# A change to a kernel

A Trainium2 kernel in raw Bass. Each change is traced through the code before it is run; then its result is given, and at the end why.

## The inputs

From the reference program:

~~~python
D_MODEL = 1024
BATCH = 1
SEQ = 256
DEPTH = 2
GRID_W = 64
CTX_LEN = 256
N_EVEN = (DEPTH + 1) // 2
N_ODD = DEPTH // 2
MIX_WIDTH = D_MODEL
DA_HEADS = 4
DA_DK = 64
DA_DV = 2 * DA_DK
MLA_HEADS = 4
MLA_NOPE = 128
MLA_ROPE = 64
MLA_V = 128
MLA_Q_LORA = 256
MLA_KV_LORA = 128
EV_IN = 3 * DA_HEADS * 2 * DA_DK + MLA_Q_LORA + MLA_KV_LORA + MLA_ROPE
NA_HEADS = 16
NA_DH = 64
NA_KH = 8
NA_KW = 16
D_FF = -(-8 * D_MODEL // (3 * 256)) * 256
ROPE_THETA = 10000.0
Q_BLOCK = 128
EPS = 1e-6
NEG_INF = -1e30
CHUNK = 64
PE_DIM = 256
M_HEADS = 4
M_DK = 256
M_DV = 256
M_QK = M_HEADS * M_DK
M_V = M_HEADS * M_DV
CONV_K = 4
R_HEADS = 4
R_DK = 256
R_DV = 512
R_QK = R_HEADS * R_DK
R_V = R_HEADS * R_DV
ROPE_BASE = 10000.0
D_FF_2 = 4 * D_MODEL
IN_SIZES = (M_QK, M_QK, M_V, M_V, M_HEADS, M_HEADS, R_QK, R_QK, R_V, R_V, D_MODEL, D_MODEL)
N_IN = M_QK * 2 + M_V * 2 + M_HEADS * 2 + R_QK * 2 + R_V * 2 + D_MODEL * 2
F_GATE_OFFSET = M_QK * 2 + M_V * 2 + M_HEADS
def setup_inputs(seed=0):
    out = dict(first_inputs(seed))
    for name, value in second_inputs(seed + 1).items():
        if name != "x":
            out[name + "_2"] = value
    return out
def setup_inputs(seed=0):
    import zlib
    import numpy as np
    out = dict(_drawn_inputs(seed))
    spreads = {}
    factors = {'da_q_g': 5.784,
     'da_k_g': 5.042,
     'da_lq1': 200.0,
     'da_lk1': 3.212,
     'da_lq2': 3.305,
     'mla_q_a_g': 8.0,
     'mla_kv_a_g': 5.48,
     'mla_q_g': 8.0,
     'mla_k_g': 8.0,
     'mla_kr_g': 8.0,
     'na_q_g': 8.0,
     'na_k_g': 8.0,
     'na_rpb': 5.832,
     'conv_b_2': 8.0,
     'm_norm_g_2': 3.234,
     'r_norm_g_2': 3.182,
     'b_ff2_2': 3.392,
     'norm3_g_2': 21.02,
     'b_ff1_2': 3.148}
    for name, (base, spread) in spreads.items():
        noise = np.random.default_rng([zlib.crc32(name.encode()), seed]).standard_normal(out[name].shape)
        drawn = base * np.exp(spread * noise) if base else spread * noise
        out[name] = __import__('jax').numpy.asarray(drawn.astype(out[name].dtype))
    for name, factor in factors.items():
        out[name] = (out[name] * factor).astype(out[name].dtype)
    return out
~~~

## The kernel

This version passes the check below. Parts that the changes do not touch are left out, as marked.

~~~python
import itertools
from contextlib import ExitStack
import numpy as np
import concourse.bass as bass
from concourse import mybir
ALU = mybir.AluOpType
ACT = mybir.ActivationFunctionType
F32 = mybir.dt.float32
F32R = mybir.dt.float32r
AX_X = mybir.AxisListType.X
P = 128
D = 1024
KD = D // P
# ... lines 14 to 29 left out
NC_ = 512
# ... lines 31 to 39 stand in the diff
EV_C = 448
MOD_BANKS = 2
EARLY_TABS = 264
# ... lines 43 to 48 stand in the diff
ROWS = [("da_q_g", 64), ("da_k_g", 64), ("lq", 128), ("lk", 128), ("da_out_g", 128), ("mla_q_a_g", 256),
# ... lines 50 to 53 left out
    at, out = 0, {}
# ... lines 55 to 89 left out
    def now(self, *step, by=1):
        self.count += by
        self.plan[(self.name, step)] = self.count
        return self.sem, by
    def after(self, *step):
        return self.sem, self.plan.get((self.name, step), 1)
# ... lines 96 to 103 left out
        for _ in range(2 if m < 3 else 1):
# ... lines 105 to 146 left out
def build_program(nc, plan, ins, out):
    x_d, ctx_d, chunks_d, cols_d, rows_d, tabs_d, modb_d, rel_d, brows_d, bgate_d, wgate_d, nrows_d, pT_d = ins
    ctx = ExitStack()
    with ctx:
        def sb(name, shape):
            return ctx.enter_context(nc.sbuf_tensor(name, shape, F32))
        def ev(name):
            return Event(ctx.enter_context(nc.semaphore(name)), name, plan)
# ... lines 155 to 168 left out
        wlo_, _ = place("w_lo", RING * CHUNK, F32R, raw_at)
        whi_, _ = place("w_hi", HI_RING * CHUNK, F32R)
        xboth_, xhi_at = place("x_hi_lo", 8192, F32R)
        xhi_, xlo_, xlo_at = xboth_[:, 0:4096], xboth_[:, 4096:8192], xhi_at + 4096
        free_a, _ = place("free_a", 4096, F32, xhi_at)
        free_b, _ = place("free_b", 4096, F32, xlo_at)
# ... lines 175 to 177 left out
        xnr_, _ = place("xn_r", 4 * D, F32R, xn_at)
        G, g_at = place("G", 4096)
        G_r, _ = place("G_r", 4096, F32R, g_at)
        SCR, scr_at = place("SCR", 2048)
        SCR_r, _ = place("SCR_r", 2048, F32R, scr_at)
# ... lines 183 to 192 left out
        modc = [bias_[:, l * 96:l * 96 + 96].rearrange("p (k c) -> p k c", c=2) for l in range(2)]
# ... lines 194 to 199 left out
        BIGR, _ = place("BIGR", n_big, F32R, big_at)
        ring = raw_[:, :].rearrange("p (s n) -> p s n", s=RING)
        w_hi = whi_[:, :].rearrange("p (s n) -> p s n", s=HI_RING)
        w_lo = wlo_[:, :].rearrange("p (s n) -> p s n", s=RING)
        PS = ctx.enter_context(nc.psum_tensor("PS", [P, 8, 512], F32))
        def col(name):
            return colt[:, cs[name][0]:cs[name][1]]
# ... lines 207 to 213 left out
        hT = {4: pair_of((xhi_, xlo_), 512, KD), 2: pair_of((xhi_, xlo_), 256, KD)}
# ... lines 215 to 221 left out
        big = lambda a, n: BIG[:, a:a + n]
# ... lines 223 to 239 left out
        mod_row_bufs = [SCR[:, :], big(8192, 2048)]
# ... lines 241 to 277 left out
        ident_in = ev("ident_in")
# ... lines 279 to 284 stand in the diff
        out_done = ev("out_done")
        vec_chain, act_chain = ev("vec_chain"), ev("act_chain")
        projected = ev("projected")
# ... lines 288 to 291 left out
        turned = ev("turned")
        copied_v, copied_s = ev("copied_v"), ev("copied_s")
# ... lines 294 to 296 left out
        scaled, full_ready, mods_ready = ev("scaled"), ev("full_ready"), ev("mods_ready")
        cond_ready, mod_rows, mod_turned = ev("cond_ready"), ev("mod_rows"), ev("mod_turned")
# ... lines 299 to 308 left out
                                                                ev("gate_turned"), ev("gate_cols"))
# ... lines 310 to 315 stand in the diff
            plan_ = {}
            def add(key, nb, tiles, dst, width=P, kind="plain"):
# ... lines 318 to 336 left out
        def turn_bank(key, b):
# ... lines 338 to 341 left out
            if key == "y0":
# ... lines 343 to 350 stand in the diff
            return col(key[0])[:, key[1] * 8 + k:key[1] * 8 + k + 1]
# ... lines 352 to 362 left out
        def _(pe):
            reader = {}
            state = {"c": 0, "b": 0, "m": 0, "unturned": None}
# ... lines 366 to 370 left out
            def take_raw(st, l):
# ... lines 372 to 379 stand in the diff
                plan.setdefault(("first chunk", st, l), c)
# ... lines 381 to 387 stand in the diff
                mm.then_inc(*projected.now(st, l, j, g))
                plan[("last chunk", st, l, j)] = c
# ... lines 390 to 393 left out
                return pe.matmul(o, lhs[1], rhs[0], start=False, stop=stop, **more)
# ... lines 395 to 401 stand in the diff
                        plan[("bias", state["c"])] = state["b"]
                        state["b"] += 1
                    for kg in deep:
                        if need and j == n0:
                            pe.wait_ge(*need(kg))
                        c, w = take_chunk(st, l)
                        by_tile = tiles_of and j == n0 and kg == 0
                        if by_tile:
                            claim(*(b for g in range(groups) for b in (2 * (g % 2), 2 * (g % 2) + 1)))
                            for kt in range(KC):
# ... lines 412 to 417 stand in the diff
                        for g in range(0 if by_tile else groups):
                            pair = (j * groups + g) % 2 if side is None else side
                            if kg == 0:
                                claim(2 * pair, 2 * pair + 1)
                            for t in range(2):
                                for kt in range(KC * kg, min(KC * kg + KC, k_tiles)):
                                    mm = product(PS[:, 2 * pair + t, 0:width], lhs(kt, 2 * g + t),
                                                 [a[:, kt - KC * kg, 0:width] for a in w], kt == 0, kt == k_tiles - 1)
                            if kg == (k_tiles - 1) // KC:
                                ends(mm, c, st, l, j, g)
                                reader[2 * pair] = reader[2 * pair + 1] = freed.after(st, l, j, g)
                            elif g == groups - 1:
                                mm.then_inc(*projected.now(("chunk", c)))
                        used(c)
                        if between:
                            between(kg)
            def project_feat(st, l, n, rhs, freed, width=256, k_tiles=KD, n0=0, need=None, between=None, tiles_of=None,
                             crossed=False, side=None, deep=None):
                per, deep = 512 // width, deep or range(-(-k_tiles // KC))
                steps = [(n0 + i, kg) for kg in deep for i in range(2)] if crossed else []
                steps += [(j, kg) for j in range(n0 + 2 * crossed, n0 + n) for kg in deep]
                for j, kg in steps:
# ... lines 440 to 442 left out
                    last = kg == (k_tiles - 1) // KC
# ... lines 444 to 471 left out
            def project_wide(st, n, both, freed, k_tiles=KD, n0=0, need=None, tiles_of=None):
                for j in range(n0, n0 + n):
                    for kg in range(-(-k_tiles // KC)):
# ... lines 475 to 497 left out
                        else:
                            mm.then_inc(*projected.now(("chunk", c)))
# ... lines 500 to 504 left out
            def sum_of_squares(key, tiles, columns=False):
# ... lines 506 to 509 left out
                if columns:
                    for t in range(2):
                        mm = pe.matmul(PS[:, b, n + t:n + t + 1], acc[:, t * P:(t + 1) * P], tab("ones")[:, 0:1],
# ... lines 513 to 525 stand in the diff
            def root_of_parts(key):
                acc, _, sq = sums[2]
# ... lines 528 to 539 left out
            def after_two(key):
                left = [None, key]
                def between(kg):
                    if left and left.pop(0):
                        sum_of_squares(key, 2, True)
                return between
            def at_steps(hooks):
                count = itertools.count()
                def between(kg):
                    hook = hooks.get(next(count))
                    if hook:
                        hook()
                return between
# ... lines 553 to 670 left out
            def mod_turn():
                if state["unturned"] is None:
                    return
                n = state["unturned"]
                state["unturned"] = None
                js = MOD_PACKS[n][1]
# ... lines 677 to 686 stand in the diff
                if seq >= len(MOD_SEQ):
                    mod_turn()
                    return
                state["m"] += 1
                l, j = MOD_SEQ[seq]
                n = next(n for n, (layer, js) in enumerate(MOD_PACKS) if layer == l and j in js)
                i, last = MOD_PACKS[n][1].index(j), len(MOD_PACKS[n][1]) - 1
# ... lines 694 to 700 stand in the diff
                for kt in range(4):
                    mm = pe.matmul(PS[32 * kt:32 * kt + 32, b, :], cond[:, 4 * kg + kt, at:at + 32], w[:, kt, :],
                                   start=first, stop=i == last and kg == 1, skip_group_check=True)
# ... lines 704 to 713 stand in the diff
            def mod_row(kg):
# ... lines 715 to 720 stand in the diff
                    pair = t % 2
                    claim(2 * pair, 2 * pair + 1)
                    for half in range(2):
                        for kt in range(k_tiles):
                            at = kt * 2 * width + half * width
                            mm = product(PS[:, 2 * pair + half, 0:width], tokens(cT)(first + kt, t),
                                         [a[:, 0, at:at + width] for a in w], kt == 0, kt == k_tiles - 1)
# ... lines 728 to 748 stand in the diff
                mod_chunk()
                lora("ukv", 2, 1, 512)
                mod_chunk()
                pe.wait_ge(*pre_turn.after("daq"))
# ... lines 753 to 759 stand in the diff
# ... lines 760 to 781 left out
# ... lines 782 to 788 stand in the diff
# ... lines 789 to 793 left out
                for part, n in enumerate(FF_PARTS[l]):
                    project_feat("ffn_in", l, n, hT[tiles], n0=n0, tiles_of=tiles_of, between=between, width=width,
                                 freed=lambda j, i: (unit_acted if i < first_u else stored).after("ffn_in", l, j, i))
                    last = part == len(FF_PARTS[l]) - 1
# ... lines 798 to 803 left out
# ... lines 804 to 822 stand in the diff
            project_tok("od_kv", 1, 1, KD, tokens(hT[4]), 2, n0=2)
# ... lines 824 to 863 left out
            for l in range(2):
# ... lines 865 to 956 left out
                for b in range(4):
# ... lines 958 to 963 left out
                    mm.then_inc(*projected.now("w_pe", l, 0, b))
# ... lines 965 to 973 left out
        def _(sp):
# ... lines 975 to 994 stand in the diff
                        heads = slice(part * 8, part * 8 + 8)
                        for t in range(TX):
                            for half in range(2):
                                row0 = NA_KH - 1 - (2 * t + half)
                                src = rel_d[:, heads, row0:row0 + NA_ROWS, :].rearrange("q h i c -> q h (i c)")
                                sp.dma_start(v["rel"][part][64 * half:64 * half + 64, t], src
                                             ).then_inc(*rel_in[part].now(by=16))
                for l in range(2):
                    if c == first("mqk", l) + RING:
                        sp.wait_ge(*(x_ready.after("ffn_out", 1, 1, 1) if l == 0 else x_ready.after("pe_g", 0, 1, 1)))
# ... lines 1005 to 1011 stand in the diff
                        sp.wait_ge(*x_ready.after("ffn_out", 1, 1, 1))
                    if b >= 2:
                        sp.wait_ge(*stored.after("bias", b - 2))
                    sp.dma_start(bias_ring[:, b % 2, :], brows_d[b:b + 1, :].partition_broadcast(P)
                                 ).then_inc(*bias_in[b % 2].now(b, by=16))
            for part in range(4):
                sp.wait_ge(*normed.after("out", 2 * part + 1))
                sp.dma_start(out[:, 512 * part:512 * part + 512], xn_[:, 512 * part:512 * part + 512]
                             ).then_inc(*out_done.now(by=16))
            sp.wait_ge(out_done.sem, out_done.count)
        @block.scalar
        def _(act):
# ... lines 1024 to 1026 left out
            chunks = plan["split chunks"]
            place_of = {c: i for i, c in enumerate(chunks)}
            state = {"split": 0}
            def split_to(last):
                while state["split"] < min(last + 1, len(chunks)):
# ... lines 1032 to 1041 stand in the diff
                split_up_to(plan["first chunk", st, l] + AHEAD - 1)
            def split_for(st, l, j):
                split_up_to(plan["last chunk", st, l, j] + AHEAD)
            def copy_turned(key, b0=0, nb=None):
                blocks, tiles, width, dst, kind = copies[key]
                for b in range(b0, b0 + (nb or blocks)):
                    src = PS[:, turn_bank(key, b), 0:tiles * P]
                    if kind in ("plain", "one"):
                        if b % 2 or kind == "one":
                            act.wait_ge(*turned.after(key, b))
                            act.activation(dst(b), src, ACT.Copy).then_inc(*copied_s.now(key, b))
# ... lines 1053 to 1055 left out
            def square(key, tiles, k):
                acc, _, sq = sums[tiles]
# ... lines 1058 to 1081 left out
            def root_mod(key, tiles):
                bank = 0 if key == ("mix", 0) else 7
                act.activation(stat[:, 20:21], eps, ACT.Sqrt)
# ... lines 1085 to 1091 stand in the diff
                    act.wait_ge(*full_ready.after(key, k))
                    act.activation(hT[tiles][0][:, k, :], full[tiles][:, k, :], ACT.Copy).then_inc(*copied_s.now(key, k))
                for k in range(KD):
                    act.wait_ge(*scaled.after(key, k))
                    for w in range(tiles // 2):
                        o = full[tiles][:, k, w * 256:w * 256 + 256]
# ... lines 1098 to 1106 stand in the diff
                act.wait_ge(*sums_ready.after(key))
                link(act.activation(stat[:, 64:64 + n], stat[:, 0:n], ACT.Sqrt, bias=eps, scale=1.0 / d),
                     root_ready, key)
            def attend(at_start, at_step):
                probT = {ph: probsT[ph].rearrange("p (b k) -> p b k", b=2) for ph in ("da", "mla")}
                def exps(ph, u):
                    d = units[ph][u]
                    s, _, _, slot = attention_banks(ph, u)
                    top, total, _ = stat_cols(ph, u)
# ... lines 1116 to 1135 left out
            def attend_pairs():
# ... lines 1137 to 1153 left out
                def copy_out(u):
                    pair, q = us[u]["out"]
                    act.wait_ge(*attended.after("na", u))
                    act.activation(yT_na[0][:, pair, q], PS[:, pair_banks(u)[2], 0:P], ACT.Copy).then_inc(*copied_s.now("na", u))
# ... lines 1158 to 1166 left out
            def modulation(n):
                act.wait_ge(*projected.after("mod", n))
                if n >= 4:
                    act.wait_ge(*mod_turned.after(n - 4))
                act.activation(mod_rows_of(n), PS[:, 5 + n % MOD_BANKS, :], ACT.Copy).then_inc(*mod_rows.now(n))
            def swiglu(l, tiles):
                for j in range(11):
                    if l:
                        split_for("ffn_in", l, j)
                    else:
                        ffn_step(first + 4 + 2 * j + 4 * sum(j >= n for n in (4, 8)))
                    for i in range(1 if l else 2):
                        n = j if l else 2 * j + i
                        if l:
                            if n >= 2:
                                act.wait_ge(*hidden.after("ffn", 1, 2 * n - 3))
                            for a in range(2):
                                o, b = SCR[:, 1024 * a + n % 2 * 512:1024 * a + n % 2 * 512 + 512], 4 * (n % 2) + 2 * a
                                act.wait_ge(*projected.after("ffn_in", 1, j, a))
                                act.activation(o.rearrange("p (s t) -> p s t", s=2), PS[:, b:b + 2, 256:512],
                                               ACT.Copy).then_inc(*copied_s.now("ffn_in", 1, j, a))
# ... lines 1188 to 1191 left out
                        act.wait_ge(*projected.after("ffn_in", l, j, i))
                        if n >= 2:
                            act.wait_ge(*hidden.after("ffn", l, 2 * n - 3 if l else n - 2))
                        act.activation(SCR[:, n % 2 * 512:n % 2 * 512 + 512], PS[:, banks_of(tiles * P, j, i)[0], :],
                                       ACT.Silu).then_inc(*unit_acted.now("ffn_in", l, j, i))
                    if l == 0 and j + 1 in (4, 8):
                        for n in range(2):
                            ffn_step(first + 4 + 2 * (j + 1 + n) + 4 * (j + 1 == 8))
# ... lines 1200 to 1207 stand in the diff
            act.activation(cond[:, :, 2 * (PACK - 1):2 * PACK], col("cond").rearrange("p (k c) -> p k c", c=2),
# ... lines 1209 to 1212 left out
            first_ev = place_of[plan["first chunk", "ev_in", 0]]
# ... lines 1214 to 1220 stand in the diff
            split_to(first_ev + 3)
# ... lines 1222 to 1224 left out
            def square_part(key, j, z, g):
                act.wait_ge(*stored.after("ev_in", 0, j, g))
# ... lines 1227 to 1229 left out
            root(("daq", 0), 16, 64)
# ... lines 1231 to 1237 stand in the diff
            for t in range(4):
                act.wait_ge(*projected.after("uq", 0, t, 0))
                act.activation(q_l0[:, t, :].rearrange("p (s n) -> p s n", s=2), PS[:, 2 * (t % 2):2 * (t % 2) + 2, 0:384],
                               ACT.Copy).then_inc(*stored_s.now("uq", 0, t, 0))
# ... lines 1242 to 1248 left out
            for t in range(4):
                act.wait_ge(*projected.after("ukv", 0, t, 0))
# ... lines 1251 to 1253 left out
                ins.then_inc(*stored_s.now("ukv", 0, t, 0))
# ... lines 1255 to 1261 stand in the diff
            act.wait_ge(*stored_s.after("ukv", 0, 3, 0))
            act.activation(big(4096, 2048), k_l0.rearrange("p t h d -> p (t h d)"), ACT.Square).then_inc(*squared.now("mlak"))
# ... lines 1264 to 1279 left out
            first = place_of[plan["first chunk", "w_out", 0]]
            copy_turned("y0", 6, 2)
            split_to(first + 2)
            for k in range(KD):
                act.wait_ge(*x_ready.after("w_out", 0, k // 4, k % 4))
                square(("ffn", 0), 4, k)
# ... lines 1286 to 1294 stand in the diff
                    split_for("ffn_out", 0, 4 + k // 4)
                act.wait_ge(*x_ready.after("ffn_out", 0, 4 + k // 4, k % 4))
# ... lines 1297 to 1302 stand in the diff
            root("naq", 32, 64)
# ... lines 1304 to 1312 left out
            for k in range(6):
                if k % 4 == 0:
                    split_for("w_out", 1, k // 4)
                if k % 2 == 0:
# ... lines 1317 to 1323 stand in the diff
                               bias=modc[1][:, 24 + k, 0:1]).then_inc(*copied_s.now(("ffn", 1), k))
# ... lines 1325 to 1449 left out
        def _(dve):
# ... lines 1451 to 1453 left out
            chunks = plan["split chunks"]
            place_of = {c: i for i, c in enumerate(chunks)}
            made = [0]
            def lo_to(last):
                while made[0] < min(last + 1, len(chunks)):
                    i = made[0]
# ... lines 1460 to 1466 stand in the diff
                lo_to(max(i for i, n in enumerate(chunks) if n <= c + AHEAD))
            def copy_turned(key, b0=0, nb=None):
                blocks, tiles, width, dst, kind = copies[key]
# ... lines 1470 to 1482 left out
            def add_square(key, tiles, k):
                acc, _, sq = sums[tiles]
# ... lines 1485 to 1495 left out
            def norm_mod(key, tiles, lead=2, mod=None, at_tile=None, ahead=None):
                whos, n = tiles // 2, tiles * P
                bank = 0 if key == ("mix", 0) else 7
                r = PS[:, bank, 0:n].rearrange("p (w t) -> p w t", w=whos)
                dve.wait_ge(*std_ready.after(key))
                link(dve.reciprocal(stat[:, 4:4 + tiles], stat[:, 0:tiles]))
                dve.tensor_tensor(sums[tiles][2][0].rearrange("p (t d) -> p t d", t=tiles),
                                  ident.unsqueeze(1).to_broadcast([P, tiles, P]),
                                  stat[:, 4:4 + tiles].unsqueeze(2).to_broadcast([P, tiles, P]),
                                  ALU.mult).then_inc(*rstd_diag.now(key))
                dve.wait_ge(*rstd_bc.after(key))
                def scale(k):
                    o = full[tiles][:, k, :].rearrange("p (w t) -> p w t", w=whos)
                    dve.tensor_tensor(o, X[:, 0:whos, k, :], r, ALU.mult).then_inc(*scaled.now(key, k))
                def low(k):
                    dve.wait_ge(*copied_s.after(key, k))
                    hi, lo = (a[:, k, :] for a in hT[tiles])
                    dve.tensor_tensor(lo, full[tiles][:, k, :], hi.bitcast(F32), ALU.subtract).then_inc(*copied_v.now(key, k))
                for k in range(lead):
                    scale(k)
                if mod:
                    modulation(*mod)
                if ahead:
                    ahead()
                for k in range(KD):
                    if k + lead < KD:
                        scale(k + lead)
                    low(k)
                    if at_tile:
                        at_tile(k)
# ... lines 1526 to 1674 left out
            def modulation(l, part):
# ... lines 1676 to 1683 stand in the diff
                    m = modc[l][:, 4 * j0:4 * (j0 + n), :]
# ... lines 1685 to 1695 stand in the diff
                tiles = 2 if l else 4
# ... lines 1697 to 1700 left out
                for j in range(2):
                    for i in range(2 if l else 4):
                        bank, slabs = banks_of(tiles * P, j, i)
# ... lines 1704 to 1707 left out
                        dve.wait_ge(*projected.after(st, l, j0 + j, i))
# ... lines 1709 to 1799 left out
# ... lines 1800 to 1806 stand in the diff
# ... lines 1807 to 1863 left out
# ... lines 1864 to 1870 stand in the diff
# ... lines 1871 to 1895 left out
# ... lines 1896 to 1905 stand in the diff
# ... lines 1906 to 1921 left out
            state = {"b": 0}
# ... lines 1923 to 2213 left out
def weight_chunks(w):
    k, n = w.shape
    kg, nb = -(-k // (KC * P)), -(-n // NC_)
    full = np.zeros((kg * KC * P, nb * NC_), w.dtype)
    full[:k, :n] = w
    return full.reshape(kg, KC, P, nb, NC_).transpose(3, 0, 2, 1, 4).reshape(nb * kg, P, CHUNK)
# ... lines 2220 to 2226 left out
def paired(w):
    g, u = w[:, :D_FF], w[:, D_FF:]
    return np.stack([g.reshape(-1, D_FF // 256, 256), u.reshape(-1, D_FF // 256, 256)], 2).reshape(w.shape)
def feature_cols(a):
    return a.reshape(-1, a.shape[-1] // P, P).transpose(2, 0, 1).reshape(P, -1)
def lay_out(i):
    chunks = []
    mod_w = [weight_chunks(i["mod_w"][l]) for l in range(2)]
    mods = [mod_w[l][2 * j + kg][None] for l, j in MOD_SEQ for kg in range(2)]
    def mod_next(n):
        chunks.extend(mods[:n])
        del mods[:n]
    def among(weights, every):
        for n, w in enumerate(weights):
            chunks.append(w[None])
            if n % every == every - 1:
# ... lines 2243 to 2263 stand in the diff
        w, b = i["w_in_2"][l], i["b_in_2"][l]
# ... lines 2265 to 2285 left out
    rows = [i["da_q_g"], i["da_k_g"], i["da_lq1"], i["da_lq2"], i["da_lk1"], i["da_lk2"], i["da_out_g"],
# ... lines 2287 to 2307 left out
    for _ in range(2):
# ... lines 2309 to 2314 left out
~~~

## The check

Each version is built for the chip and then run in the instruction-level simulator with its race detector on. The run must end, and the outputs must be finite and agree with the reference within bounds. A version can fail by a data race, a semaphore race, a deadlock, NaN or inf, wrong values, a read of memory that it has not written, or a refusal by the build. The simulator fills memory that was never written with NaN and refuses most reads of bytes that still belong to an earlier tile. The race detector takes semaphore waits and drains, with what follows from them, as order. Queue order serves between TensorE's matmuls and transposes, except in the row-tile case below; on another engine it does not order a compute instruction's write after an earlier compute instruction's read, whatever the distance. It also counts as data races, when nothing orders them, two engines on one PSUM bank and 32-partition quadrant, reads included; two matmuls from different row tiles of one tiling mode into one bank and quadrant; and two Pool instructions in which different Q7 cores both read or both write the same 16 partitions, the cores being counted from each operand's start partition. A wait on an engine's compute instruction covers its earlier compute instructions. Most reads of SBUF or PSUM bytes last written under another tensor's name are refused, padding included.

## Change 1, to the kernel above

~~~diff
--- before.py
+++ after.py
@@ -31,9 +31,10 @@
 KC = 4
 CHUNK = KC * NC_
 FF_PARTS = ((4, 4, 3), (11,))
-MOD_PARTS = (((0, 1, 2, 3), (4, 5, 6, 7, 10, 11), (8, 9)), (tuple(range(12)),))
-MOD_PACKS = [(0, (0, 1, 2, 3)), (0, (4, 5, 6, 7)), (0, (10, 11)), (0, (8, 9)),
+MOD_PARTS = (((0, 2), (1, 3), (4, 5, 6, 7, 10, 11), (8, 9)), ((0, 1, 2, 3, 4, 5, 6, 7), (8, 9, 10, 11)))
+MOD_PACKS = [(0, (0, 2)), (0, (1, 3)), (0, (4, 5, 6, 7)), (0, (10, 11)), (0, (8, 9)),
              (1, (0, 1, 2, 3)), (1, (4, 5, 6, 7)), (1, (8, 9, 10, 11))]
+LAST_PACK = {(0, 0): 0, (0, 1): 1, (0, 2): 3, (0, 3): 4, (1, 0): 6, (1, 1): 7}
 PACK = 4
 COND_W = 32 + 2 * (PACK - 1)
 MOD_SEQ = [(l, j) for l in range(2) for part in MOD_PARTS[l] for j in part]
@@ -43,6 +44,8 @@
 RING = 4
 HI_RING = 3
 AHEAD = HI_RING - 1
+EARLY = 9
+EARLY_SLOTS = {4: 0, 7: 1, 8: 2}
 REL_W = 2 * GRID_W - 1
 COLS = [("cond", 2 * KD), ("mix_g", 2 * KD), ("ffn_g", 2 * KD), ("n1", 2 * KD), ("n2", 2 * KD), ("n3", 2 * KD),
         ("b_mqk", 32), ("b_rqk", 32), ("conv_w", 128), ("conv_b", 32), ("b_ff1", 64), ("b_ff2", 2 * KD), ("fin_g", KD)]
@@ -279,6 +282,7 @@
         tab_in, x_in, rel_in, wgate_in = ev("tab_in"), ev("x_in"), [ev("rel_in0"), ev("rel_in1")], ev("wgate_in")
         modb_in, nrows_in, pT_in = ev("modb_in"), ev("nrows_in"), ev("pT_in")
         w_in = [ev(f"w_in{i}") for i in range(RING)]
+        early_in = {c: ev(f"early_in{c}") for c in range(EARLY) if c not in EARLY_SLOTS}
         bias_in = [ev(f"bias_in{i}") for i in range(2)]
         hi_ready, lo_ready = ev("hi_ready"), ev("lo_ready")
         shifted, pT_ready, wgate_ready = ev("shifted"), ev("pT_ready"), ev("wgate_ready")
@@ -310,6 +314,17 @@
         u_bc, exp_arg = ev("u_bc"), ev("exp_arg")
         tok_acted, shift_ready = ev("tok_acted"), ev("shift_ready")
         hidden = ev("hidden")
+        def slot_of(c):
+            return (3, 1, 2, 0)[(c - EARLY) % RING] if c >= EARLY else EARLY_SLOTS[c]
+        def held_before(c):
+            return c - RING if c >= EARLY + RING else {EARLY + 1: 7, EARLY + 2: 8, EARLY + 3: 4}.get(c)
+        def raw_of(c):
+            if c < EARLY and c not in EARLY_SLOTS:
+                at = CHUNK * (c - (c > 4))
+                return big(at, CHUNK)
+            return ring[:, slot_of(c), :]
+        def arrival(c):
+            return early_in[c] if c < EARLY and c not in EARLY_SLOTS else w_in[slot_of(c)]
         def gate(l, kind, k, who):
             return modc[l][:, kind * 8 + k, who:who + 1]
         def copy_plan():
@@ -343,8 +358,7 @@
                 return b % 4
             return (4, 5, 0, 1)[b % 4] if key[0] == "ym" else 4 + b % 4
         def mod_rows_of(n):
-            at = (0, 512, 1536)[n] if n < 3 else (n % 4) * 512
-            return mod_row_bufs[0 if n < 3 else 1][:, at:at + 512]
+            return mod_row_bufs[0 if n < 4 else 1][:, n % 4 * 512:n % 4 * 512 + 512]
         def gain_of(key, k):
             if key == "out":
                 return col("fin_g")[:, k:k + 1]
@@ -372,8 +386,8 @@
                 c = state["c"]
                 state["c"] += 1
                 plan.setdefault(("first chunk", st, l), c)
-                pe.wait_ge(*w_in[c % RING].after(c))
-                return c, ring[:, c % RING, :].rearrange("p (k n) -> p k n", k=KC)
+                pe.wait_ge(*arrival(c).after(c))
+                return c, raw_of(c).rearrange("p (k n) -> p k n", k=KC)
             def take_chunk(st, l, k_tiles=KC):
                 c = state["c"]
                 state["c"] += 1
@@ -381,7 +395,7 @@
                 hi_slot = len(split) % HI_RING
                 split.append(c)
                 pe.wait_ge(*lo_ready.after(c))
-                return c, tuple(a.rearrange("p (k n) -> p k n", k=k_tiles) for a in (w_hi[:, hi_slot, :], w_lo[:, c % RING, :]))
+                return c, tuple(a.rearrange("p (k n) -> p k n", k=k_tiles) for a in (w_hi[:, hi_slot, :], w_lo[:, slot_of(c), :]))
             def used(c):
                 projected.alias("used", c)
             def ends(mm, c, st, l, j, g=0):
@@ -395,7 +409,7 @@
             def tokens(pair):
                 return lambda kt, t: tuple(a[:, kt, t * P:(t + 1) * P] for a in pair)
             def project_tok(st, l, n, k_tiles, lhs, groups=1, freed=stored, n0=0, biased=False, need=None, between=None,
-                            width=NC_, tiles_of=None, side=None, deep=None):
+                            width=NC_, tiles_of=None, side=None, deep=None, at_tile=None):
                 deep = deep or range(-(-k_tiles // KC))
                 for j in range(n0, n0 + n):
                     if biased and 0 in deep:
@@ -412,6 +426,8 @@
                                 pe.wait_ge(*copied_v.after(tiles_of, kt))
                                 for b in range(2 * groups):
                                     mm = product(PS[:, b, 0:width], lhs(kt, b), [a[:, kt, 0:width] for a in w], kt == 0, False)
+                                if at_tile and kt in at_tile:
+                                    at_tile[kt]()
                             mm.then_inc(*projected.now(("chunk", c)))
                         elif tiles_of and j == n0:
                             pe.wait_ge(*copied_v.after(tiles_of, KD - 1))
@@ -513,13 +529,15 @@
                                        start=True, stop=True)
                 mm.then_inc(*sums_bc.now(key))
                 reader[b] = std_ready.after(key)
-            def root_of_squares(key, tiles, bank=7):
+            def root_of_squares(key, tiles, bank=7, beside=None):
                 acc, n = sums[tiles][0], tiles * P
                 pe.wait_ge(*x_summed.after(key, KD - 1))
                 claim(bank)
                 for t in range(tiles):
                     mm = pe.matmul(PS[:, bank, t:t + 1], acc[:, t * P:(t + 1) * P], tab("ones")[:, 0:1], start=True, stop=True)
                 mm.then_inc(*sums_bc.now(key))
+                if beside:
+                    beside()
                 pe.wait_ge(*rstd_diag.after(key))
                 pe.matmul(PS[:, bank, 0:n], tab("ones"), sums[tiles][2][0], start=True, stop=True).then_inc(*rstd_bc.now(key))
                 reader[bank] = scaled.after(key, KD - 1)
@@ -677,10 +695,10 @@
                 claim(4)
                 pe.wait_ge(*mod_rows.after(n))
                 rows = mod_rows_of(n)
-                by_row = PS[:, 4, 0:96].rearrange("p (j s c) -> p j s c", s=4, c=2)
+                by_row = PS[:, 4, 0:96].rearrange("p (j s c) -> p j s c", s=4, c=2)[:, js[0]:js[-1] + 1:js[1] - js[0]]
                 sel = tab("sel_c")[:, 0:2 * len(js)].rearrange("p (j c) -> p j c", c=2)
                 for s in range(4):
-                    mm = pe.matmul(by_row[:, js[0]:js[-1] + 1, s, :], rows[:, s * P:s * P + P], sel, start=True, stop=True)
+                    mm = pe.matmul(by_row[:, :, s, :], rows[:, s * P:s * P + P], sel, start=True, stop=True)
                 mm.then_inc(*mod_turned.now(n))
             def mod_chunk():
                 seq, kg = divmod(state["m"], 2)
@@ -694,7 +712,6 @@
                 b = 5 + n % MOD_BANKS
                 first = i == 0 and kg == 0
                 if first:
-                    mod_turn()
                     claim(b)
                 c, w = take_raw("mod", l)
                 at = 2 * (PACK - 1 - i)
@@ -704,10 +721,13 @@
                 if i == last and kg == 1:
                     mm.then_inc(*projected.now("mod", n))
                     reader[b] = mod_rows.after(n)
-                    state["unturned"] = n
                 else:
                     mm.then_inc(*projected.now(("chunk", c)))
                 used(c)
+                if i == 0 and kg == 1:
+                    mod_turn()
+                if i == last and kg == 1:
+                    state["unturned"] = n
             def mod_end(l, part):
                 mod_turn()
                 reader[4] = mod_stored.after(l, part)
@@ -715,6 +735,13 @@
                 if kg == 1:
                     mod_chunk()
                     mod_chunk()
+            def mod_pairs(n):
+                left = [n]
+                def between(kg):
+                    if kg == 1 and left[0]:
+                        left[0] -= 1
+                        mod_row(kg)
+                return between
             def lora(st, first, k_tiles, width):
                 c, w = take_chunk(st, 0, 1)
                 for t in range(4):
@@ -728,21 +755,27 @@
                     ends(mm, c, st, 0, t)
                     reader[2 * pair] = reader[2 * pair + 1] = stored_s.after(st, 0, t, 0)
                 used(c)
+            def mod_pair():
+                mod_chunk()
+                mod_chunk()
             def even_mixer():
-                def ev_in(j, mods, tiles_of=None):
+                def ev_in(j, mods, tiles_of=None, at_tile=None):
                     project_tok("ev_in", 0, 1, KD, tokens(hT[4]), 2, n0=j, tiles_of=tiles_of, between=mods,
-                                width=NC_ if j else EV_C)
+                                width=NC_ if j else EV_C, at_tile=at_tile)
                 def mods(first, second):
                     def between(kg):
                         for _ in range((first, second)[kg]):
                             mod_chunk()
                     return between
-                ev_in(0, mods(1, 2), ("mix", 0))
+                def second_rows():
+                    mod_pair()
+                    mod_pair()
+                ev_in(0, mods(0, 2), ("mix", 0), {1: second_rows, 2: lambda: mod_end(0, 1)})
                 ev_in(1, mods(2, 2))
                 pe.wait_ge(*pre_turn.after("mla_c"))
                 turn("mlac", 3, 4, lambda b, t: zc[:, t, b * P:(b + 1) * P])
                 turn_halves("mlakr", 1, lambda b, t, half: zc[:, t, 384:448])
-                ev_in(2, mods(1, 2))
+                ev_in(2, mods(2, 2))
                 pe.wait_ge(*copied_v.after("mlac", 2))
                 pe.wait_ge(*copied_s.after("mlac", 2))
                 lora("uq", 0, 2, 384)
@@ -753,7 +786,7 @@
                 turn("daq", 4, 4, lambda b, t: zq[:, t, b * P:(b + 1) * P])
                 def turn_dak(kg):
                     if kg == 0:
-                        mod_end(0, 1)
+                        mod_end(0, 2)
                         pe.wait_ge(*pre_turn.after("dak"))
                         turn("dak", 4, 4, lambda b, t: zk[:, t, b * P:(b + 1) * P])
                 ev_in(3, turn_dak)
@@ -782,7 +815,7 @@
                 turn_y(6, 2)
             def swiglu(l, tiles):
                 width = tiles * P
-                between = None if l else mod_row
+                between = None if l else mod_pairs(8)
                 tiles_of = ("ffn", l)
                 first_u = 1 if l else 2
                 n0 = 0
@@ -804,19 +837,22 @@
                     tiles_of = None
             pe.wait_ge(*cond_ready.after())
             pe.wait_ge(*ident_in.after())
-            for _ in range(4):
-                mod_chunk()
+            mod_pair()
             root_of_squares(("mix", 0), 4, 0)
-            for _ in range(4):
-                mod_chunk()
+            mod_pair()
             mod_end(0, 0)
             even_mixer()
             project_feat("w_out", 0, 2, y4T, width=512, freed=updated("w_out", 0), need=copied("y0"), between=mod_row)
-            mod_end(0, 2)
-            root_of_squares(("ffn", 0), 4)
+            mod_pair()
+            mod_end(0, 3)
+            root_of_squares(("ffn", 0), 4, beside=mod_chunk)
+            mod_chunk()
             swiglu(0, 4)
-            root_of_squares(("mix", 1), 4)
-            project_tok("od_q", 1, 2, KD, tokens(hT[4]), 1, tiles_of=("mix", 1))
+            mod_pair()
+            mod_chunk()
+            root_of_squares(("mix", 1), 4, beside=mod_chunk)
+            project_tok("od_q", 1, 2, KD, tokens(hT[4]), 1, tiles_of=("mix", 1),
+                        between=at_steps({1: lambda: mod_end(1, 1)}))
             project_tok("od_kv", 1, 2, KD, tokens(hT[4]), 2)
             pe.wait_ge(*pre_turn.after("naq"))
             turn("naq", 8, 2, lambda b, t: nq[:, t, b * P:(b + 1) * P])
@@ -975,20 +1011,20 @@
             def first(st, l):
                 return plan.get(("first chunk", st, l), -9)
             sp.dma_start(colt[:, :], cols_d).then_inc(*cols_in.now(by=16))
-            sp.dma_start(ring[:, 0, :], chunks_d[0]).then_inc(*w_in[0].now(0, by=16))
+            sp.dma_start(raw_of(0), chunks_d[0]).then_inc(*arrival(0).now(0, by=16))
             sp.dma_start(tabt[:, 0:EARLY_TABS], tabs_d[:, 0:EARLY_TABS]).then_inc(*ident_in.now(by=16))
             sp.dma_start(mod_bias, modb_d).then_inc(*modb_in.now(by=16))
             for c in range(1, n_chunks):
-                if c == 2:
+                if c == 1:
                     sp.dma_start(X[:, 0, :, :], x_d).then_inc(*x_in.now(by=16))
                     sp.dma_start(X[:, 1, :, :], ctx_d).then_inc(*x_in.now(by=16))
-                if c == 2 * len(MOD_PARTS[0][0]) + 3:
+                if c == 11:
                     sp.dma_start(tabt[:, EARLY_TABS:], tabs_d[:, EARLY_TABS:]).then_inc(*tab_in.now(by=16))
                     sp.dma_start(rowt[:, :], rows_d.partition_broadcast(P)).then_inc(*tab_in.now(by=16))
                     sp.dma_start(wgate[:, :], wgate_d).then_inc(*wgate_in.now(by=16))
                     sp.dma_start(bgate[:, :, :], bgate_d).then_inc(*wgate_in.now(by=16))
-                if c >= RING:
-                    sp.wait_ge(*projected.after("used", c - RING))
+                if held_before(c) is not None:
+                    sp.wait_ge(*projected.after("used", held_before(c)))
                 for part in range(2):
                     if c == first("w_out", 1) + 1 + part:
                         sp.wait_ge(*(projected.after("od_kv", 1, 3, 1) if part else turned.after("nak", 7)))
@@ -1005,7 +1041,7 @@
                         sp.dma_start(G[:, 0:3072], nrows_d[l:l + 1, :].partition_broadcast(P)
                                      ).then_inc(*nrows_in.now(l, by=16))
                         sp.dma_start(pT[:, :], pT_d[:, l, :]).then_inc(*pT_in.now(l, by=16))
-                sp.dma_start(ring[:, c % RING, :], chunks_d[c]).then_inc(*w_in[c % RING].now(c, by=16))
+                sp.dma_start(raw_of(c), chunks_d[c]).then_inc(*arrival(c).now(c, by=16))
                 if ("bias", c - 2) in plan:
                     b = plan[("bias", c - 2)]
                     if b == 0:
@@ -1032,10 +1068,10 @@
                     i = state["split"]
                     n = chunks[i]
                     state["split"] += 1
-                    act.wait_ge(*w_in[n % RING].after(n))
+                    act.wait_ge(*arrival(n).after(n))
                     if i >= HI_RING:
                         act.wait_ge(*projected.after("used", chunks[i - HI_RING]))
-                    act.activation(w_hi[:, i % HI_RING, :], ring[:, n % RING, :], ACT.Copy).then_inc(*hi_ready.now(n))
+                    act.activation(w_hi[:, i % HI_RING, :], raw_of(n), ACT.Copy).then_inc(*hi_ready.now(n))
             def split_up_to(c):
                 split_to(max(i for i, n in enumerate(chunks) if n <= c))
             def split_before(st, l):
@@ -1085,7 +1121,7 @@
                 act.wait_ge(*sums_bc.after(key))
                 act.activation(stat[:, 0:tiles], PS[:, bank, 0:tiles], ACT.Sqrt, bias=eps,
                                scale=1.0 / D).then_inc(*std_ready.now(key))
-            def norm_mod(key, tiles, part, middle=None):
+            def norm_mod(key, tiles, part, middle=None, at=4):
                 l, kind = key[1], 0 if key[0] == "mix" else 3
                 act.wait_ge(*mods_ready.after(l, part))
                 def high(k):
@@ -1098,9 +1134,11 @@
                         ins = act.activation(o, o, ACT.Identity, bias=modc[l][:, kind * 8 + k, w:w + 1],
                                              scale=modc[l][:, kind * 8 + 8 + k, w:w + 1])
                     ins.then_inc(*full_ready.now(key, k))
-                    if k:
+                    if k and not (at == 3 and k == 4):
                         high(k - 1)
-                    if k == 4 and middle:
+                    if k == at and middle:
+                        if at == 3:
+                            high(k)
                         middle()
                 high(KD - 1)
             def root(key, n, d):
@@ -1200,8 +1238,8 @@
             def ffn_step(at):
                 split_to(at + 1)
                 n = (at - first - 4) // 2
-                if n in (4, 8, 12):
-                    modulation(3 + n // 4)
+                if n in (2, 6):
+                    modulation(5 + n // 6)
                 split_to(at + 2)
             act.wait_ge(*cols_in.after())
             act.wait_ge(*const_ready.after())
@@ -1214,7 +1252,11 @@
             root_mod(("mix", 0), 4)
             modulation(0)
             split_to(first_ev)
-            norm_mod(("mix", 0), 4, 0, lambda: split_to(first_ev + 1))
+            def second_half():
+                modulation(1)
+                act.wait_ge(*mods_ready.after(0, 1))
+                split_to(first_ev + 1)
+            norm_mod(("mix", 0), 4, 0, second_half, 3)
             split_to(first_ev + 2)
             root("cq", 4, 256)
             root("ckv", 4, 128)
@@ -1231,7 +1273,7 @@
             split_to(first_ev + 5)
             square_part("daq", 1, zq, 1)
             root(("daq", 1), 16, 64)
-            modulation(1)
+            modulation(2)
             split_to(first_ev + 6)
             square_part("dak", 2, zk, 0)
             root(("dak", 0), 16, 64)
@@ -1255,7 +1297,7 @@
                 if t == 0:
                     root(("dak", 1), 16, 64)
             split_to(first_ev + 8)
-            modulation(2)
+            modulation(3)
             copy_turned("daq")
             split_to(first_ev + 9)
             root("mlaq", 16, 192)
@@ -1286,9 +1328,9 @@
                 if k == 3:
                     split_to(first + 3)
                     split_to(first + 4)
-            modulation(3)
+            modulation(4)
             root_mod(("ffn", 0), 4)
-            norm_mod(("ffn", 0), 4, 2, lambda: split_to(first + 5))
+            norm_mod(("ffn", 0), 4, 3, lambda: split_to(first + 5))
             swiglu(0, 4)
             for k in range(KD):
                 if k % 4 == 0:
@@ -1297,6 +1339,7 @@
                 square(("mix", 1), 4, k)
             root_mod(("mix", 1), 4)
             norm_mod(("mix", 1), 4, 0)
+            modulation(7)
             split_for("od_q", 1, 1)
             act.wait_ge(*stored.after("od_q", 1, 1, 0))
             act.activation(xn_[:, 0:2048], nq.rearrange("p t c -> p (t c)"), ACT.Square).then_inc(*squared.now("naq"))
@@ -1317,7 +1360,7 @@
                     act.wait_ge(*x_ready.after("w_out", 1, k // 4, k % 4 // 2))
                 square(("ffn", 1), 2, k)
             root_mod(("ffn", 1), 2)
-            act.wait_ge(*mods_ready.after(1, 0))
+            act.wait_ge(*mods_ready.after(1, 1))
             for k in range(KD):
                 act.wait_ge(*scaled.after(("ffn", 1), k))
                 act.activation(hT[2][0][:, k, :], full[2][:, k, :], ACT.Identity,
@@ -1460,7 +1503,7 @@
                     made[0] += 1
                     c = chunks[i]
                     dve.wait_ge(*hi_ready.after(c))
-                    dve.tensor_tensor(w_lo[:, c % RING, :], ring[:, c % RING, :], w_hi[:, i % HI_RING, :].bitcast(F32),
+                    dve.tensor_tensor(w_lo[:, slot_of(c), :], raw_of(c), w_hi[:, i % HI_RING, :].bitcast(F32),
                                       ALU.subtract).then_inc(*lo_ready.now(c))
             def lo_for(st, l, j):
                 c = plan["last chunk", st, l, j]
@@ -1676,8 +1719,7 @@
                 if l == 0:
                     dve.wait_ge(*modb_in.after())
                 js = sorted(MOD_PARTS[l][part])
-                dve.wait_ge(*mod_turned.after(max(n for n, (layer, _) in enumerate(MOD_PACKS)
-                                                  if layer == l and n <= (0, 2, 3)[part] + 6 * l)))
+                dve.wait_ge(*mod_turned.after(LAST_PACK[l, part]))
                 runs = [j for j in js if j - 1 not in js]
                 for j0 in runs:
                     n = next(i for i in range(1, 13) if j0 + i not in js)
@@ -1685,11 +1727,12 @@
                     bias = mod_bias[:, l, 4 * j0:4 * (j0 + n)].unsqueeze(2).to_broadcast([P, 4 * n, 2])
                     ins = dve.tensor_tensor(m, PS[:, 4, 8 * j0:8 * (j0 + n)].rearrange("p (k c) -> p k c", c=2), bias, ALU.add)
                     link(ins, *((mod_stored, l, part) if j0 == runs[-1] else (vec_chain,)))
-                for kind, name in ((1, "mix_g"), (4, "ffn_g")):
-                    if 2 * kind + 1 not in js:
+                for j, name in ((2, "mix_g"), (3, "mix_g"), (8, "ffn_g"), (9, "ffn_g")):
+                    if j not in js:
                         continue
-                    m = modc[l][:, kind * 8:kind * 8 + 8, :]
-                    g = col(name)[:, l * 8:l * 8 + 8].unsqueeze(2).to_broadcast([P, 8, 2])
+                    m = modc[l][:, 4 * j:4 * j + 4, :]
+                    at = l * 8 + j % 2 * 4
+                    g = col(name)[:, at:at + 4].unsqueeze(2).to_broadcast([P, 4, 2])
                     link(dve.scalar_tensor_tensor(m, m, 1.0, g, ALU.add, ALU.mult))
                 link(dve.memset(small[:, 17:18], 0.0), mods_ready, l, part)
             def residual(st, l, kind, j0=0, key=None, before_bank=None):
@@ -1800,7 +1843,7 @@
             for k in range(KD):
                 add_square(("mix", 0), 4, k)
             ev = place_of[plan["first chunk", "ev_in", 0]]
-            norm_mod(("mix", 0), 4, KD, (0, 0), None, lambda: lo_to(ev))
+            norm_mod(("mix", 0), 4, KD, (0, 0), lambda k: modulation(0, 1) if k == 3 else None, lambda: lo_to(ev))
             lo_to(ev + 1)
             dve.wait_ge(*tab_in.after())
             dve.wait_ge(*wgate_in.after())
@@ -1864,7 +1907,7 @@
             dve.wait_ge(*lam_exp.after())
             link(dve.tensor_tensor(small[:, 22:23], small[:, 21:22], small[:, 20:21], ALU.subtract))
             link(dve.tensor_scalar(neg_lam, small[:, 22:23], -LAM_INIT, None, ALU.add))
-            modulation(0, 1)
+            modulation(0, 2)
             ev_store(3)
             yd = y4[:, :, 0:512].rearrange("p t (g d) -> p t g d", g=4)
             def copy_latent():
@@ -1896,10 +1939,11 @@
             copy_turned("y0", 6, 2)
             steps = {(0, 0): 12, (1, 0): 13, (1, 1): 14}
             residual("w_out", 0, 2, 0, ("ffn", 0), lambda j, i: lo_to(ev + steps.get((j, i), 0)))
-            norm_mod(("ffn", 0), 4, 2, (0, 2), lambda k: lo_to(ev + 15) if k == 5 else None)
+            norm_mod(("ffn", 0), 4, 2, (0, 3), lambda k: lo_to(ev + 15) if k == 5 else None)
             swiglu(0, 4, ("mix", 1))
             norm_mod(("mix", 1), 4, 2, None, lambda k: lo_for("ffn_out", 0, 5) if k == 3 else None)
             store("od_q", 1, 2, 1, lambda j, g: nq[:, :, j * 512:(j + 1) * 512])
+            modulation(1, 1)
             dve.wait_ge(stored.sem, stored.count)
             group_rms("naq", nq.rearrange("p t (g d) -> p t g d", d=64), xn_, [(0, 16, row("na_q_g"))], by_act=True)
             link(dve.memset(small[:, 16:17], 0.0), pre_turn, "naq")
@@ -2243,21 +2287,26 @@
                 mod_next(every)
     for l in range(2):
         if l == 0:
-            mod_next(8)
+            mod_next(4)
             ev_w = i["ev_w_in"][0]
             for n, w in enumerate(np.concatenate([weight_chunks(ev_w[:, 1536:]), weight_chunks(ev_w[:, 0:1024])])):
                 chunks.append(w[None])
-                mod_next((1, 2, 2, 2, 1, 2)[n])
+                mod_next((4, 2, 2, 2, 2, 2)[n])
             among(np.concatenate([flat_chunk(i["mla_w_uq"][0]), flat_chunk(i["mla_w_ukv"][0])]), 1)
             chunks.append(weight_chunks(ev_w[:, 1024:1536]))
         else:
             chunks.append(weight_chunks(i["od_w_in"][0]))
         among(weight_chunks(i["w_out"][l]), 2)
+        if l == 0:
+            mod_next(4)
         n0 = 0
         for n in FF_PARTS[l]:
-            among(weight_chunks(paired(i["ffn_w_in"][l])[:, 512 * n0:512 * (n0 + n)]), 2)
-            among(weight_chunks(i["ffn_w_out"][l][256 * n0:256 * (n0 + n)]), 2)
+            in_w = weight_chunks(paired(i["ffn_w_in"][l])[:, 512 * n0:512 * (n0 + n)])
+            out_w = weight_chunks(i["ffn_w_out"][l][256 * n0:256 * (n0 + n)])
+            for weights in (in_w, out_w):
+                among(weights, 2 if len(mods) > 4 else len(weights) + 1)
             n0 += n
+        mod_next(4)
     cuts = [0, 2048, 3072, 4096, 4104, 6152, 8200, 10248, 11272, 12296]
     brows = []
     for l in range(2):
~~~

### Trace

1. Hunks in order.
- MOD_PARTS, MOD_PACKS, LAST_PACK: layer 0 has packs (0,2),(1,3),(4..7),(10,11),(8,9); layer 1 has packs 5, 6, 7 and two parts.
- EARLY, EARLY_SLOTS, early_in, slot_of, held_before, raw_of, arrival: chunks 0,1,2,3,5,6 go into BIG with their own semaphores; chunks 4,7,8 go into ring slots 0,1,2.
- mod_rows_of: n<4 in SCR, n>=4 in BIG 8192.., 512 columns each.
- take_raw, take_chunk: new slots. project_tok: at_tile. root_of_squares: beside.
- mod_turn: a stepped slice of bank 4. mod_chunk: the turn moves to the second chunk of a pack.
- mod_pairs(8), mod_pair, the even mixer's hooks, od_q's hook.
- SP: x load at c == 1, tables at c == 11, the held_before wait.
- ACT: split from raw_of, norm_mod with `at`, modulation indices. DVE: modulation by LAST_PACK, half gains, at_tile modulation(0,1), modulation(1,1).
- lay_out: counts of mod chunks between weights.

2. Early slots. `at = CHUNK * (c - (c > 4))` gives offsets 0, 2048, 4096, 6144 for c=0..3, 8192 for 5 and 10240 for 6, ending at 12288. The ring from 9 on uses slots (3,1,2,0): 9→3 has no earlier holder; 10→1 waits on 7, 11→2 on 8, 12→0 on 4; 13→3 waits on c-4=9. Those holders agree with EARLY_SLOTS. Whether other BIG tenants touch the first 12288 columns this early depends on omitted lines, so nothing is asserted there.

3. Is the PE's chunk order the layout's order at the start? PE: mod_pair twice takes 0..3. ev_in(0) takes 4; `{1: second_rows...}` takes 5,6,7,8 during tile 1; kg=1 takes 9, then two mods 10,11. Layout: mod_next(4), weight 4, mod_next(4), weight 9, mod_next(2). These agree. ev_in(1): 12, 13-14, 15, 16-17; ev_in(2): 18, 19-20, 21, 22-23, matching the remaining 2,2,2,2. uq 24, mod 25, ukv 26, mod 27 match `among(..., 1)`, and ev_in(3) 28 and 29 match the `chunks.append(weight_chunks(ev_w[:, 1024:1536]))` after it. Mods used: 4+4+10+2=20, which is parts 0, 1 and 2 (4+4+12), so mod_end(0,2) has its packs.

4. Can the hook in ev_in(0) deadlock? PE at tile 2 runs mod_end(0,1), which waits mod_rows(1). ACT supplies it in second_half at k=3, after high(3), needing scaled(0..3). DVE passes `lead=KD`, so all eight scales precede its low(k). PE needs copied_v 0..2 before that turn; DVE issues low(0..3) before modulation(0,1), which waits mod_turned(1). The first split is made before by split_to(first_ev) and lo_to(ev). ACT's wait for mods_ready(0,1) is then fed by DVE. No cycle.

5. Are the modulation bytes right? Pack 0 writes j=0 and 2 with the slice `js[0]:js[-1] + 1:js[1] - js[0]` = 0:3:2; pack 1 writes 1 and 3 with 1:4:2. DVE runs for (0,2) are [0] and [2], each n=1. Tiles k<4 read modc k (j=0) and 8+k (j=2); k>=4 read j=1 and 3, after part 1 is awaited. Gains for j=2 use columns l*8..+4, for j=3 +4..+8. Pack (10,11) gives step 1. This closes on the index arithmetic.

6. w_out. `weight_chunks(i["w_out"][l])` has kg=2, nb=2: 4 chunks, two pairs of mods; PE's mod_row runs twice. Mods used 24. Then layout mod_next(4); PE takes mod_pair, beside mod_chunk, mod_chunk: 4. The pack-4 turn happens inside that mod_pair at i=0, kg=1, before mod_end(0,3). Used 28, left 48-28=20.

7. Does the FFN layout hold eight pairs, as `mod_pairs(8)` needs? In lay_out, `among(weights, 2 if len(mods) > 4 else len(weights) + 1)` tests the count once per weight group, not per pair.
- Part 0, n=4: in_w has 2048 columns, nb=4, kg=2, 8 chunks. 20>4, so four pairs; 12 left.
- out_w is 1024 x 1024: 4 chunks. 12>4, so two pairs; 8 left.
- Part 1 in_w: 8 chunks. 8>4, so four pairs; 0 left.
- Part 1 out_w: none. The final mod_next(4) finds an empty list.
That is ten pairs, not eight.

8. PE side. The ffn_out call is in omitted lines; does it use `between`? The old numbers settle it: layout put 24 mods as 4+2+4+2 pairs, and ACT's old pack waits at steps 4, 8 and 12 fit one pair per step with out steps included. So PE spends pairs 1-4 in part 0 in, 5-6 in out, 7-8 on the first two column blocks of part 1 in. There `left[0]` reaches 0.
- Third block, layout after pair 8: w w m m w w m m. PE takes w w for block three and no mods, then for block four takes two chunks, which are mod weights of layer 1.
- ffn_out of part 1 then starts with the two weight chunks of block four and the last two mod chunks.
- The four trailing mod takes (mod_pair, mod_chunk, beside) expect mod chunks; layout has FFN weights there.
The chunks are taken by number alone: `chunks_d[c]` goes to raw_of(c), with no name to match.

9. Does the slip turn into a stall or a refusal? The total is the same on both sides (48 mods and the same weights), every chunk is P x CHUNK, and every wait follows the PE's numbering through plan. So there is no stall, and all bytes are written. The streams realign only after the trailing takes, with hidden columns, ffn_out products and layer 1's columns 8..11 of modulation made from wrong weights. Products of finite weights stay finite.

10. Remaining places. ACT's modulation(5) at step 2 and (6) at step 6 fit pairs 2 and 6; modulation(7) after norm_mod(mix,1) precedes PE's mod_end(1,1), and DVE's modulation(1,1) follows od_q's store. Bank 4 is outside od_q's 0..3. No cycle. The BIG tenancy of step 2 stays the one unproven race risk.

11. Weighing: the order mismatch in step 7 is certain on every schedule and gives finite wrong numbers in layer 0's FFN and beyond. A race over early BIG bytes is only possible. Forecast: the run should end and the outputs should disagree with the reference.

Verdict before the run: it gives wrong values (chance of passing: 5 in 100).

### Result

The version failed with a data race.

~~~text
PsumBankConflict: PSUM bank conflict (core 0): PE WRITE(PS) and the earlier Activation READ(PS) both use PSUM bank 5, partitions 0-31, and nothing orders them: the earlier instruction is Activation instruction #47 and engine PE is only synchronized with Activation instructions through #46.
Prior Instruction I-15349 : ACT Activation wait:S[turned]>=2 out=[dt.float32r@xn_r_57_set+512:[[4096, 128], [1, 512]]] in=[dt.float32@PS_set+2560:[[4096, 128], [1, 512]], 0, 1, 0] func=ActivationFunctionType.Copy  update:S[copied_s]++1
Current Instruction I-452 :  PE Matmult wait:S[w_in2]>=64 out=[dt.float32@PS_set+2560:[[4096, 32], [1, 512]]] in=[dt.float32@raw_49_set+4096:[[8192, 128], [1, 512]], dt.float32@bias_ring_69_set+544:[[1024, 128], [1, 32]]] start_tensor_calc=False stop_tensor_calc=False tile_size=(128, 32) tile_position=(0, 0) 
~~~

## Trying a fix

The PE matmul waits for `w_in2` >= 64, the fourth load of slot 2 after chunks 8, 11 and 15. That is chunk 19, the first modulation chunk of `ev_in(2, mods(2, 2))`. Six of pack (4, 5, 6, 7)'s eight chunks precede `turn("mlac", ...)`. The Activation copy (`turned` >= 2, offset 2560) likely reads that turn's block 1 in bank 5. `mod_chunk` claims only when `first`, so nothing orders chunk 19, and the turn also overwrites the open sum. The new `MOD_PACKS` renumbered this pack from 1 to 2, moving it from bank 6 to 5 under `b = 5 + n % MOD_BANKS`. Flipping the parity in writer and reader restores every shifted pack's old bank; a claim alone would not save the sum. Step 7's layout mismatch also needs mending: pairs must stop at four left.

~~~diff
--- before.py
+++ after.py
@@ -710,5 +710,5 @@
                 n = next(n for n, (layer, js) in enumerate(MOD_PACKS) if layer == l and j in js)
                 i, last = MOD_PACKS[n][1].index(j), len(MOD_PACKS[n][1]) - 1
-                b = 5 + n % MOD_BANKS
+                b = 5 + (n + 1) % MOD_BANKS
                 first = i == 0 and kg == 0
                 if first:
@@ -1207,5 +1207,5 @@
                 if n >= 4:
                     act.wait_ge(*mod_turned.after(n - 4))
-                act.activation(mod_rows_of(n), PS[:, 5 + n % MOD_BANKS, :], ACT.Copy).then_inc(*mod_rows.now(n))
+                act.activation(mod_rows_of(n), PS[:, 5 + (n + 1) % MOD_BANKS, :], ACT.Copy).then_inc(*mod_rows.now(n))
             def swiglu(l, tiles):
                 for j in range(11):
@@ -2305,5 +2305,7 @@
             out_w = weight_chunks(i["ffn_w_out"][l][256 * n0:256 * (n0 + n)])
             for weights in (in_w, out_w):
-                among(weights, 2 if len(mods) > 4 else len(weights) + 1)
+                for at in range(0, len(weights), 2):
+                    chunks.append(weights[at:at + 2])
+                    mod_next(2 if len(mods) > 4 else 0)
             n0 += n
         mod_next(4)
~~~

Pack (4, 5, 6, 7) returns to bank 6, where the earlier version kept it open across the same turn, and pack (10, 11) returns to bank 5. The layout now gives 4 + 2 + 2 = 8 pairs in the FFN and leaves four chunks for the end, as `mod_pairs(8)` and the trailing takes consume. Open risks are the new row place at SCR columns 1024 to 1535 and the early chunks in BIG, whose other users are left out. A pass is somewhat more likely than not. Chance of passing: 66 in 100.

The patched version passed the check.

The pass confirms that the two edits together meet the check. Neither the bank lines nor the layout lines ran alone, and nothing ran on a chip. The patch is a cure: it adds no wait and gives up no part of the change. The block that reads bank 5 was a guess at left-out lines of `turn_bank`. Banks still follow the pack number, so a later renumbering could repeat the fault; a fixed bank per pack would prevent it.

## Why change 1 failed

An accumulation group that stays open across other work needs that work to leave its partial sum and written-bits alone, and its accesses ordered against the other engines' accesses to the same bank and quadrant. Here, with no claim when the group resumes, that takes a PSUM bank that the turn does not use. The printed `claim(b)` runs only `if first`, so a resumed group waits for no later user of its bank. Before the change this pack was open across the same turn with seven of its eight chunks summed, and bank 6 alone protected it.

The PSUM page of the Trainium skill says that a TensorE write against a ScalarE read of one bank and quadrant is an error on the chip. A chip is harmed, and a wait alone would leave the partial sum overwritten.

The layout has its own rule: chunks are matched by number alone, so it must place each chunk where the PE takes it. Here `mod_pairs(8)` ends in the middle of a weight group, which a test made once per group cannot follow.

The trace in hindsight. Step 3 counted the chunks up to 19 correctly but stopped at chunk order. No step evaluated `b = 5 + n % MOD_BANKS`, although step 1 listed the renumbered packs, and step 10 looked only at bank 4.

The printed `else 4 + b % 4` would put block 1 of the turn in bank 5. It would also put block 2 in bank 6, where both passing versions hold the open pack, so the left-out lines of `turn_bank` must place that block elsewhere. With `claim(b)` only under `if first`, the clash in bank 5 was to be suspected from the printed code, and the message confirms it. Step 10 was false in calling the BIG tenancy the one unproven race risk. Step 11 therefore weighed no other race, and its forecast that the run should end was false. Step 9 names too many modulation blocks: the eight pairs still carry the right weights through block 9 of layer 1, so the trailing takes would spoil only blocks 10 and 11.

Steps 7 and 8 hold on recount: 20 mods left, laid out as four, two and four pairs against `mod_pairs(8)`. This is a second real fault by the code. The patched version tests `len(mods) > 4` per pair and does not have it. Its wrong values were never seen in a run, since the race stopped the check first.

To carry over. When a change renumbers accumulation groups whose PSUM bank is computed from the group number, recompute each group's bank and list every other user of it between the group's first and last matmul, especially where the bank is claimed only at the first.
